# A change to a kernel

A Trainium2 kernel in Tile for eight cores. Each change is traced through the code before it is run; then its result is given, and at the end why.

## The inputs

From the reference program:

~~~python
D_MODEL = 1024
BATCH = 1
SEQ = 256
DEPTH = 1
HEAD_DIM = D_MODEL // 16
N_FOX_HEADS = 8
N_MOBA_HEADS = 8
FOX_WIDTH = N_FOX_HEADS * HEAD_DIM
MOBA_WIDTH = N_MOBA_HEADS * HEAD_DIM
IN_COLS = 3 * FOX_WIDTH + N_FOX_HEADS + 3 * MOBA_WIDTH + 2 * D_MODEL
Q_BLOCK = 128
MOBA_BLOCK = 256
MOBA_TOPK = 3
MOBA_Q_CHUNK = 32
PEER_HEADS = 8
PEER_N_KEYS = 128
PEER_N_EXPERTS = PEER_N_KEYS * PEER_N_KEYS
PEER_TOPK = 16
PEER_QUERY_DIM = 256
PEER_HALF = PEER_QUERY_DIM // 2
PEER_TOKEN_CHUNK = 128
EPS = 1e-6
NEG = -1e30
kernel_name = "hybrid_fox_moba_peer_adaln_block"
_drawn_inputs = setup_float32
def setup_float32(seed: int = 0) -> dict:
    key = jax.random.key(0)
    ks = jax.random.split(key, 20)
    D = D_MODEL
    nrm = lambda k, shape, s: jax.random.normal(k, shape, jnp.float32) * s
    return {
        "x": nrm(ks[0], (BATCH, SEQ, D), 1.0),
        "c": nrm(ks[1], (BATCH, D), 1.0),
        "w_ada": nrm(ks[2], (DEPTH, D, 6 * D), D ** -0.5),
        "b_ada": nrm(ks[3], (DEPTH, 6 * D), 0.02),
        "norm1_g": 1.0 + nrm(ks[4], (DEPTH, D), 0.05),
        "w_in": nrm(ks[5], (DEPTH, D, IN_COLS), D ** -0.5),
        "b_fgate": jnp.linspace(1.0, 4.0, N_FOX_HEADS, dtype=jnp.float32)[None, :] + nrm(ks[6], (DEPTH, N_FOX_HEADS), 0.1),
        "fox_q_g": 1.0 + nrm(ks[7], (DEPTH, HEAD_DIM), 0.05),
        "fox_k_g": 1.0 + nrm(ks[8], (DEPTH, HEAD_DIM), 0.05),
        "moba_q_g": 1.0 + nrm(ks[9], (DEPTH, HEAD_DIM), 0.05),
        "moba_k_g": 1.0 + nrm(ks[10], (DEPTH, HEAD_DIM), 0.05),
        "w_up_fox": nrm(ks[11], (DEPTH, FOX_WIDTH, D), FOX_WIDTH ** -0.5),
        "w_up_moba": nrm(ks[12], (DEPTH, MOBA_WIDTH, D), MOBA_WIDTH ** -0.5),
        "w_out": nrm(ks[13], (DEPTH, D, D), D ** -0.5),
        "norm2_g": 1.0 + nrm(ks[14], (DEPTH, D), 0.05),
        "w_peer_q": nrm(ks[15], (DEPTH, D, PEER_HEADS * PEER_QUERY_DIM), D ** -0.5),
        "peer_sub_keys": nrm(ks[16], (DEPTH, PEER_HEADS, 2, PEER_N_KEYS, PEER_HALF), PEER_HALF ** -0.5),
        "peer_u": nrm(ks[17], (DEPTH, PEER_N_EXPERTS, D), D ** -0.5),
        "peer_v": nrm(ks[18], (DEPTH, PEER_N_EXPERTS, D), (PEER_HEADS * PEER_TOPK) ** -0.5),
    }
def setup_float32(seed=0):
    import zlib
    import numpy as np
    out = dict(_drawn_inputs(seed))
    spreads = {}
    factors = {'b_ada': 3.555,
     'norm1_g': 3.81,
     'fox_q_g': 8.0,
     'fox_k_g': 8.0,
     'moba_q_g': 8.0,
     'moba_k_g': 8.0,
     'norm2_g': 7.963}
    for name, (base, spread) in spreads.items():
        noise = np.random.default_rng([zlib.crc32(name.encode()), seed]).standard_normal(out[name].shape)
        drawn = base * np.exp(spread * noise) if base else spread * noise
        out[name] = jnp.asarray(drawn.astype(out[name].dtype))
    for name, factor in factors.items():
        out[name] = (out[name] * factor).astype(out[name].dtype)
    return out
def setup_inputs():
    return {k: jnp.asarray(v).astype(jnp.bfloat16) for k, v in setup_float32(0).items()}
~~~

## The kernel

This version passes the check below.

~~~python
import concourse.bass as bass
from concourse import mybir
F32 = mybir.dt.float32
BF = mybir.dt.bfloat16
U32 = mybir.dt.uint32
AL = mybir.AluOpType
ACT = mybir.ActivationFunctionType
AX = mybir.AxisListType
GROUPS = [list(range(8))]
ALL = ("core_a", "core_b", "hbm")
def input_shard_spec():
    return {
        "c": (None, ALL),
        "w_ada": (None, ALL, None),
        "w_up_fox": (None, None, ALL),
        "w_up_moba": (None, None, ALL),
        "w_out": (None, ALL, None),
        "w_peer_q": (None, None, ALL),
        "peer_sub_keys": (None, ALL, None, None, None),
        "peer_u": (None, ALL, None),
        "peer_v": (None, ALL, None),
    }
def kernel(tc, ins, outs):
    nc = tc.nc
    V, S, P, T = nc.vector, nc.scalar, nc.gpsimd, nc.tensor
    mm = T.matmul
    def exchange(dst, src, pat, kind):
        with tc.collective(replica_groups=GROUPS, shared_outs=[dst], sems=1) as cc:
            (r,) = cc.sems
            inc = cc.remote_dma_broadcast_einops(dst, src, remote_sem=r, **{kind: pat})
            cc.wait_inc(r, inc, acquire=[dst])
    def gather(dst, src):
        exchange(dst, src, "R p f -> S p R f", "repeat")
    def alltoall(dst, src):
        exchange(dst, src, "R p S f -> S p R f", "rearrange")
    def dep(later, earlier, sync=True):
        cls = mybir.DependencyClass.Sync if sync else mybir.DependencyClass.NoSync
        tc.add_manual_dep(later.ins, earlier.ins.name, mybir.DependencyInfo(cls, mybir.DependencyReason.DATA),
                          reason="order")
    with tc.sbuf_pool(name="sb", bufs=1) as sb, tc.psum_pool(name="ps", bufs=6) as psp, \
            tc.psum_pool(name="pr", bufs=2) as psr:
        shared = {"xn": "s0", "ga": "s0", "wa2": "s2", "wt": "s2", "wa1": "s3", "gs0": "s3", "xT": "s4", "gs1": "s4",
                  "sq": "s5", "h2": "s5", "hh": "s6", "oa0": "s6", "hl": "s7", "oa1": "s7", "wg": "s8", "ob0": "s8",
                  "wi": "s9", "ob1": "s9", "ya": "s10", "yo_s": "s10", "xo_s": "s11", "yo_r": "s11"}
        def tile(name, shape, dt=F32):
            return sb.tile(shape, dt, name=name, tag=shared.get(name, name))
        def bank(name, dt=F32, pool=psp):
            n = 512 if dt == F32 else 1024
            return pool.tile([128, n], dt, name=name, tag="bank")
        last_act = [S.preload_act_table_set("natural_log_exp_and_others")]
        def act(*a, **k):
            i = S.activation(*a, **k)
            dep(i, last_act[0], sync=False)
            return i
        def switch(name, prev):
            i = S.preload_act_table_set(name)
            dep(i, prev, sync=False)
            last_act[0] = i
            return i
        win = ins["w_in"][0]
        cc_ = tile("cc", [128, 1], BF)
        S.dma_start(out=cc_[:], in_=ins["c"][0].rearrange("(p o) -> p o", o=1))
        xT = tile("xT", [128, 8, 256], BF)
        nc.sync.dma_start_transpose(out=xT[:], in_=ins["x"][0])
        wa1 = tile("wa1", [128, 2048], BF)
        nc.sync.dma_start(out=wa1[:], in_=ins["w_ada"][0, :, 0:2048])
        pid = nc.sync.partition_id()
        pidv = V.partition_id()
        vec = tile("vec", [72, 128], BF)
        V.memset(vec[64:72, :], 0.0)
        S.dma_start(out=vec[0:8, :], in_=ins["norm1_g"][0].rearrange("(k p) -> k p", p=128))
        S.dma_start(out=vec[8:16, :], in_=ins["norm2_g"][0].rearrange("(k p) -> k p", p=128))
        S.dma_start(out=vec[16:64, :], in_=ins["b_ada"][0].rearrange("(k p) -> k p", p=128))
        for row, lo, nm in ((64, 0, "fox_q_g"), (64, 64, "moba_q_g"), (65, 0, "fox_k_g"), (65, 64, "moba_k_g")):
            S.dma_start(out=vec[row:row + 1, lo:lo + 64], in_=ins[nm][:, :])
        brow = tile("brow", [128, 8], BF)
        V.memset(brow[:], 0.0)
        S.dma_start(out=brow[0:1, :], in_=ins["b_fgate"][:, :])
        wi = tile("wi", [128, 8, 392], BF)
        def load_wi(j, o):
            return nc.sync.dma_start(out=wi[:, :, j * 64:(j + 1) * 64],
                                     in_=win[:, bass.ds(pid * 64 + o, 64)].rearrange("(k p) c -> p k c", p=128))
        for j, o in enumerate((0, 1544, 512)):
            load_wi(j, o)
        ones_b = tile("ones_b", [128, 128], BF)
        V.memset(ones_b[:], 1.0)
        ident = tile("ident", [128, 128], BF)
        P.affine_select(out=ident[:], in_=ones_b[:], pattern=[[1, 128]], base=0, channel_multiplier=-1,
                        compare_op=AL.is_equal, fill=0.0)
        eps = tile("eps", [128, 1])
        V.memset(eps[:], 1e-6)
        bones = tile("bones", [128, 128])
        V.memset(bones[:], 0.0)
        V.memset(bones[0:64, 0:64], 1.0)
        V.memset(bones[64:128, 64:128], 1.0)
        ones_f = tile("ones_f", [128, 128])
        P.memset(ones_f[:], 1.0)
        identf = tile("identf", [128, 128])
        P.affine_select(out=identf[:], in_=ones_f[:], pattern=[[1, 128]], base=0, channel_multiplier=-1,
                        compare_op=AL.is_equal, fill=0.0)
        tri = tile("tri", [128, 256])
        P.memset(tri[:, 128:256], 1.0)
        P.affine_select(out=tri[:, 0:128], in_=ones_f[:], pattern=[[1, 128]], base=0, channel_multiplier=-1,
                        compare_op=AL.is_ge, fill=0.0)
        negm = tile("negm", [128, 128], BF)
        zer = tile("zer", [128, 128])
        P.memset(zer[:], 0.0)
        P.affine_select(out=negm[:], in_=zer[:], pattern=[[-1, 128]], base=0, channel_multiplier=1,
                        compare_op=AL.is_ge, fill=-1e30)
        slopes = tile("slopes", [128, 8])
        for r in range(8):
            P.memset(slopes[:, r:r + 1], 8.0 * 2.0 ** -(r + 1))
        alib = tile("alib", [128, 256], BF)
        kpos = tile("kpos", [1, 256])
        P.iota(kpos[:], pattern=[[1, 256]], base=0, channel_multiplier=0, allow_small_or_imprecise_dtypes=True)
        P.memset(alib[:], 0.0)
        iota = tile("iota", [128, 128, 16], BF)
        iok = tile("iok", [128, 16, 16], BF)
        P.iota(iota[:], pattern=[[1, 128], [0, 16]], base=0, channel_multiplier=0, allow_small_or_imprecise_dtypes=True)
        P.iota(iok[:], pattern=[[0, 16], [1, 16]], base=0, channel_multiplier=0, allow_small_or_imprecise_dtypes=True)
        ec = tile("ec", [128, 1])
        act(ec[:], cc_[:], ACT.Exp, scale=-1.0)
        V.tensor_scalar_add(ec[:], ec[:], 1.0)
        V.reciprocal(ec[:], ec[:])
        V.tensor_tensor(ec[:], ec[:], cc_[:], AL.mult)
        sc = tile("sc", [128, 2], BF)
        V.tensor_copy(sc[:, 0:1], ec[:])
        V.tensor_tensor(sc[:, 1:2], ec[:], sc[:, 0:1], AL.subtract)
        def modulation(name, w, n):
            pm = bank(f"pm{name}")
            for j in range(n):
                i_ = mm(pm[:, 2 * j:2 * j + 2], w[:, j * 128:(j + 1) * 128], sc[:], start=(j == 0), stop=(j == n - 1))
            mp = tile(f"mp{name}", [128, n])
            V.tensor_reduce(mp[:], pm[:, 0:2 * n].rearrange("p (j two) -> p j two", two=2), AX.X, AL.add)
            mg = tile(f"mg{name}", [128, 8, n])
            gather(mg[:], mp[:])
            m = tile(f"m{name}", [128, n])
            V.tensor_reduce(m[:], mg[:].rearrange("p r j -> p j r"), AX.X, AL.add)
            return m, i_
        m1, mod_mm = modulation("1", wa1, 16)
        for j, o in ((3, 2056), (4, 1024), (5, 2568)):
            i_ = load_wi(j, o)
            if j == 3:
                dep(i_, mod_mm)
        nc.sync.dma_start(out=wi[:, :, 384:392], in_=win[:, 1536:1544].rearrange("(k p) c -> p k c", p=128))
        sq = tile("sq", [128, 2, 8, 128], BF)
        xv = xT[:].rearrange("p k (b t) -> p b k t", b=2)
        V.tensor_tensor(sq[:, 0], xv[:, 0], xv[:, 0], AL.mult)
        act(sq[:, 1], xv[:, 1], ACT.Square)
        rst = tile("rst", [128, 2, 128])
        xn = tile("xn", [128, 2, 8, 128])
        for b in range(2):
            ps = bank(f"ssq{b}")
            for k in range(8):
                mm(ps[:, 0:128], ones_b[:], sq[:, b, k, :], start=(k == 0), stop=(k == 7))
            act(rst[:, b], ps[:, 0:128], ACT.Ln, scale=1.0 / 1024, bias=eps[:])
            act(rst[:, b], rst[:, b], ACT.Exp, scale=-0.5)
        V.tensor_tensor(xn[:, 0], xv[:, 0], rst[:, 0].unsqueeze(1).to_broadcast([128, 8, 128]), AL.mult)
        P.tensor_tensor(xn[:, 1], xv[:, 1], rst[:, 1].unsqueeze(1).to_broadcast([128, 8, 128]), AL.mult)
        pvt = bank("pvt", BF)
        T.transpose(pvt[:, 0:72], vec[:], ident[0:72, 0:72])
        vt = tile("vt", [128, 72])
        V.tensor_copy(vt[:], pvt[:, 0:72])
        gg = tile("gg", [128, 1])
        V.tensor_tensor(gg[:], vt[:, 64:65], vt[:, 65:66], AL.mult)
        bvt = vt[:, 16:64]
        a1 = tile("a1", [128, 8])
        V.tensor_tensor(a1[:], m1[:, 8:16], bvt[:, 8:16], AL.add)
        V.scalar_tensor_tensor(a1[:], a1[:], 1.0, vt[:, 0:8], AL.add, AL.mult)
        sh1 = tile("sh1", [128, 8])
        bhl = tile("bhl", [128, 8, 2], BF)
        V.tensor_tensor(sh1[:], m1[:, 0:8], bvt[:, 0:8], AL.add)
        V.tensor_copy(bhl[:, :, 0], sh1[:])
        V.tensor_tensor(bhl[:, :, 1], sh1[:], bhl[:, :, 0], AL.subtract)
        hh = tile("hh", [128, 2, 8, 128], BF)
        hl = tile("hl", [128, 2, 8, 128], BF)
        for b in range(2):
            for k in range(8):
                act(hh[:, b, k, :], xn[:, b, k, :], ACT.Copy, scale=a1[:, k:k + 1])
                V.scalar_tensor_tensor(hl[:, b, k, :], xn[:, b, k, :], a1[:, k:k + 1], hh[:, b, k, :], AL.mult, AL.subtract)
        uT = tile("uT", [128, 8, 2048], BF)
        def load_u(i):
            return nc.sync.dma_start_transpose(out=uT[:, :, i * 256:(i + 1) * 256],
                                               in_=ins["peer_u"][0, i * 256:(i + 1) * 256, :])
        for i in range(3):
            load_u(i)
        kT = tile("kT", [128, 256], BF)
        nc.sync.dma_start_transpose(out=kT[:].unsqueeze(1), in_=ins["peer_sub_keys"][0, 0].rearrange("a n c -> (a n) c"))
        wg = tile("wg", [128, 8, 2, 128], BF)
        for j in range(2):
            nc.sync.dma_start(out=wg[:, :, j, :],
                              in_=win[:, bass.ds(pid * 128 + 3080 + j * 1024, 128)].rearrange("(k p) c -> p k c", p=128))
        wup = tile("wup", [128, 8, 128], BF)
        nc.sync.dma_start(out=wup[0:64], in_=ins["w_up_fox"][0].rearrange("(h p) c -> p h c", p=64))
        nc.sync.dma_start(out=wup[64:128], in_=ins["w_up_moba"][0].rearrange("(h p) c -> p h c", p=64))
        wo = tile("wo", [128, 1024], BF)
        wq = tile("wq", [128, 8, 256], BF)
        wa2 = tile("wa2", [128, 4096], BF)
        vv = tile("vv", [128, 16, 1024], BF)
        def load_v(i, src="peer_v"):
            return nc.sync.dma_start(out=vv[:, 2 * i:2 * i + 2, :],
                                     in_=ins[src][0, i * 256:(i + 1) * 256, :].rearrange("(a p) d -> p a d", p=128))
        bcol = tile("bcol", [128, 3])
        fbias = tile("fbias", [128, 8])
        pbias = bank("pbias")
        for j in range(2):
            for k in range(8):
                mm(pbias[:, 2 * j:2 * j + 2], wi[:, k, j * 128:(j + 1) * 128], bhl[:, k, :],
                   start=(j == 0 and k == 0), stop=(j == 1 and k == 7))
        V.tensor_reduce(bcol[:, 0:2], pbias[:, 0:4].rearrange("p (j two) -> p j two", two=2), AX.X, AL.add)
        def value_bias():
            pvb = bank("pvb")
            for k in range(8):
                mm(pvb[:, 0:2], wi[:, k, 256:384], bhl[:, k, :], start=(k == 0), stop=False)
            for c in range(2):
                for k in range(8):
                    mm(pvb[:, 16:24], bhl[:, k, c:c + 1].to_broadcast([128, 128]), wi[:, k, 384:392], start=False, stop=False)
            mm(pvb[:, 16:24], ones_b[:], brow[:], start=False, stop=True)
            V.tensor_reduce(bcol[:, 2:3], pvb[:, 0:2], AX.X, AL.add)
            V.tensor_copy(fbias[:], pvb[:, 16:24])
        qkn = tile("qkn", [128, 2, 256])
        qkb = tile("qkb", [128, 2, 256])
        sqk = tile("sqk", [128, 2, 256])
        rqk = tile("rqk", [128, 2, 256])
        vs = tile("vs", [128, 2, 128], BF)
        fz = tile("fz", [128, 2])
        fa = tile("fa", [128, 2])
        lf = tile("lf", [128, 2])
        def project(b):
            pz = bank(f"pz{b}")
            for k in range(8):
                for j in range(2):
                    mm(pz[:, j * 128:(j + 1) * 128], wi[:, k, j * 128:(j + 1) * 128], hh[:, b, k, :],
                       start=(k == 0 and j == 0), stop=False)
            for k in range(8):
                for j in range(2):
                    mm(pz[:, j * 128:(j + 1) * 128], wi[:, k, j * 128:(j + 1) * 128], hl[:, b, k, :],
                       start=False, stop=(k == 7 and j == 1))
            for j in range(2):
                act(sqk[:, b, j * 128:(j + 1) * 128], pz[:, j * 128:(j + 1) * 128], ACT.Square, bias=bcol[:, j:j + 1])
            V.tensor_scalar(qkb[:, b, 0:128], pz[:, 0:128], bcol[:, 0:1], gg[:, 0:1], AL.add, AL.mult)
            V.tensor_scalar(qkb[:, b, 128:256], pz[:, 128:256], bcol[:, 1:2], None, AL.add)
            pn = bank(f"pn{b}")
            mm(pn[:, 0:256], bones[:], sqk[:, b], start=True, stop=True)
            act(rqk[:, b], pn[:, 0:256], ACT.Ln, scale=1.0 / 64, bias=eps[:])
            act(rqk[:, b], rqk[:, b], ACT.Exp, scale=-0.5)
            if b == 0:
                value_bias()
            pv = bank(f"pv{b}")
            for k in range(8):
                mm(pv[:, 0:136], hh[:, b, k, :], wi[:, k, 256:392], start=(k == 0), stop=False)
            for k in range(8):
                mm(pv[:, 128:136], hl[:, b, k, :], wi[:, k, 384:392], start=False, stop=(k == 7))
            o = slice(b, b + 1)
            V.tensor_tensor(fz[:, o], pv[:, bass.ds(pidv + 128, 1)], fbias[:, bass.ds(pidv, 1)], AL.add)
            V.scalar_tensor_tensor(fa[:, o], fz[:, o], -1.0, fz[:, o], AL.mult, AL.min)
            act(fa[:, o], fa[:, o], ACT.Exp)
            act(fa[:, o], fa[:, o], ACT.Ln, bias=1.0)
            V.tensor_scalar(fz[:, o], fz[:, o], 0.0, None, AL.min)
            V.tensor_tensor(lf[:, o], fa[:, o], fz[:, o], AL.subtract)
            V.tensor_scalar(lf[:, o], lf[:, o], 8.0, None, AL.mult)
            V.tensor_tensor(qkn[:, b], qkb[:, b], rqk[:, b], AL.mult)
            V.tensor_copy(vs[:, b], pv[:, 0:128])
        pb = tile("pb", [128, 2, 384], BF)
        pe = tile("pe", [128, 2, 384])
        pt = tile("pt", [128, 2, 384], BF)
        y_own = tile("y_own", [128, 2, 128], BF)
        ya = tile("ya", [128, 2, 8, 128], BF)
        rz = tile("rz", [128, 2, 2])
        def scores(q):
            c0, n = ((0, 128), (128, 256))[q]
            pss = [bank(f"s{q}{h}")[:, 0:n] for h in range(2)]
            mm(pss[1], ones_b[:], alib[:, 0:n], start=True, stop=False)
            mm(pss[0], lf[:, 0:1].to_broadcast([128, 128]), tri[:, 0:n], start=True, stop=False)
            if q:
                mm(pss[0][:, 128:256], lf[:, 1:2].to_broadcast([128, 128]), tri[:, 0:128], start=False, stop=False)
            mx = tile(f"mx{q}", [128, 2])
            for h in range(2):
                mm(pss[h][:, n - 128:n], ident[:], negm[:], start=False, stop=False)
            for h in range(2):
                r_ = slice(64 * h, 64 * h + 64)
                for kb in range(q + 1):
                    mm(pss[h][:, kb * 128:(kb + 1) * 128], qkn[r_, q, 0:128], qkn[r_, kb, 128:256],
                       start=False, stop=(kb == q))
                V.tensor_reduce(mx[:, h:h + 1], pss[h], AX.X, AL.max)
            nm = tile(f"nm{q}", [128, 2])
            V.tensor_scalar(nm[:], mx[:], -0.125, None, AL.mult)
            zs = tile(f"zs{q}", [128, 2])
            for h in range(2):
                act(pe[:, h, c0:c0 + n], pss[h], ACT.Exp, scale=0.125, bias=nm[:, h:h + 1],
                    accum_out=zs[:, h:h + 1])
            V.reciprocal(rz[:, q], zs[:])
            for h in range(2):
                V.tensor_scalar(pb[:, h, c0:c0 + n], pe[:, h, c0:c0 + n], rz[:, q, h:h + 1], None, AL.mult)
        def values(q):
            c0, n = ((0, 128), (128, 256))[q]
            ptp = bank(f"ptp{q}", BF)
            ptv = ptp[:, 0:2 * n].rearrange("p (h c) -> p h c", h=2)
            for h in range(2):
                for c in range(0, n, 128):
                    T.transpose(ptv[:, h, c:c + 128], pb[:, h, c0 + c:c0 + c + 128], ident[:])
            V.tensor_copy(pt[:, 0, c0:c0 + n], ptv[:, 0, :])
            S.copy(pt[:, 1, c0:c0 + n], ptv[:, 1, :])
            py = bank(f"py{q}")
            for h in range(2):
                r_ = slice(64 * h, 64 * h + 64)
                for kb in range(q + 1):
                    mm(py[r_, 0:128], vs[:, kb, r_], pt[:, h, c0 + kb * 128:c0 + (kb + 1) * 128],
                       start=(kb == 0), stop=(kb == q))
            i_ = V.tensor_scalar(y_own[:, q], py[:, 0:128], bcol[:, 2:3], None, AL.add)
            gather(ya[:, q], y_own[:, q])
            return i_
        def transpose_u(e):
            pu_ = bank(f"ut{e}", BF)
            for k in range(8):
                T.transpose(pu_[:, k * 128:(k + 1) * 128], vv[:, e, k * 128:(k + 1) * 128], ident[:])
            S.copy(uT[:, :, e * 128:(e + 1) * 128], pu_[:].rearrange("p (k c) -> p k c", k=8))
        sg = tile("sg", [128, 2, 256])
        gb = tile("gb", [128, 2])
        def gate_bias():
            pgb = bank("pgb")
            for j in range(2):
                for k in range(8):
                    mm(pgb[:, 2 * j:2 * j + 2], wg[:, k, j, :], bhl[:, k, :], start=(j == 0 and k == 0), stop=(j == 1 and k == 7))
            V.tensor_reduce(gb[:], pgb[:, 0:4].rearrange("p (j two) -> p j two", two=2), AX.X, AL.add)
        def gates(b):
            pg = bank(f"pg{b}")
            for j in range(2):
                for k in range(8):
                    mm(pg[:, j * 128:(j + 1) * 128], wg[:, k, j, :], hh[:, b, k, :], start=(j == 0 and k == 0),
                       stop=(j == 1 and k == 7))
            for j in range(2):
                V.tensor_scalar(sg[:, b, j * 128:(j + 1) * 128], pg[:, j * 128:(j + 1) * 128], gb[:, j:j + 1], -40.0,
                                AL.add, AL.max)
            act(sg[:, b], sg[:, b], ACT.Exp, scale=-1.0)
            act(sg[:, b], sg[:, b], ACT.Ln, bias=1.0)
            act(sg[:, b], sg[:, b], ACT.Exp, scale=-1.0)
        mxa = tile("mxa", [128, 2, 256])
        mix = tile("mix", [128, 2, 128], BF)
        xo_s = tile("xo_s", [128, 2, 8, 8, 16], BF)
        xo_r = tile("xo_r", [128, 2, 8, 128], BF)
        x2 = tile("x2", [128, 2, 8, 16])
        x2d = tile("x2d", [128, 2, 8, 16])
        sq2 = tile("sq2", [128, 2, 8, 16], BF)
        rs2 = tile("rs2", [128, 2, 16])
        xa2 = tile("xa2", [128, 2, 8, 16])
        h2o = tile("h2o", [128, 2, 8, 16], BF)
        h2 = tile("h2", [128, 2, 8, 128], BF)
        h2v = h2[:].rearrange("p b r (k t) -> p b k r t", k=8)
        def bc(ap):
            return ap.unsqueeze(2).to_broadcast([128, 8, 16])
        def sum_over_cores(name, rec):
            pr_ = bank(name)
            for r in range(8):
                i_ = mm(pr_[:, 0:128], ident[:], rec[:, r, :], start=(r == 0), stop=(r == 7))
            return pr_[:, 0:128], i_
        first_up = []
        def mixer(b):
            for j in range(2):
                pu = bank(f"pu{b}{j}")
                for h in range(8):
                    i_ = mm(pu[:, 0:128], wup[64 * j:64 * j + 64, h, :], ya[64 * j:64 * j + 64, b, h, :],
                            start=(h == 0), stop=(h == 7))
                first_up.append(i_)
                V.tensor_tensor(mxa[:, b, j * 128:(j + 1) * 128], sg[:, b, j * 128:(j + 1) * 128], pu[:, 0:128], AL.mult)
            V.tensor_tensor(mix[:, b], mxa[:, b, 0:128], mxa[:, b, 128:256], AL.add)
            for g in range(2):
                po = bank(f"xo{b}{g}")
                for i in range(4):
                    d = 4 * g + i
                    mm(po[:, i * 128:(i + 1) * 128], wo[:, d * 128:(d + 1) * 128], mix[:, b], start=True, stop=True)
                (V.tensor_copy if g else S.copy)(xo_s[:, b, :, 4 * g:4 * g + 4, :].rearrange("p s i t -> p i s t"),
                                                 po[:].rearrange("p (i s t) -> p i s t", i=4, s=8))
            alltoall(xo_r[:, b], xo_s[:, b].rearrange("p s i t -> p s (i t)"))
        def second_norm(b):
            red, first = sum_over_cores(f"xor{b}", xo_r[:, b])
            V.tensor_tensor(x2[:, b], red.rearrange("p (k t) -> p k t", k=8), bc(gate1), AL.mult)
            V.tensor_tensor(x2[:, b], x2[:, b], xo[:, b], AL.add)
            act(sq2[:, b], x2[:, b], ACT.Square)
            ps2 = bank(f"ssq2{b}")
            for k in range(8):
                mm(ps2[:, 0:16], ones_b[:], sq2[:, b, k, :], start=(k == 0), stop=(k == 7))
            act(rs2[:, b], ps2[:, 0:16], ACT.Ln, scale=1.0 / 1024, bias=eps[:])
            last_ln = act(rs2[:, b], rs2[:, b], ACT.Exp, scale=-0.5)
            V.tensor_tensor(xa2[:, b], x2[:, b], bc(a2[:]), AL.mult)
            V.tensor_tensor(xa2[:, b], xa2[:, b], rs2[:, b].unsqueeze(1).to_broadcast([128, 8, 16]), AL.mult)
            V.tensor_tensor(h2o[:, b], xa2[:, b], bc(shift2), AL.add)
            gather(h2[:, b], h2o[:, b].rearrange("p k t -> p (k t)"))
            return last_ln, first
        V.tensor_scalar(alib[0:1, :], kpos[:], slopes[0:1, bass.ds(pidv, 1)], None, AL.mult)
        xo = tile("xo", [128, 2, 8, 16])
        for b in range(2):
            V.tensor_copy(xo[:, b], xT[:, :, bass.ds(pidv * 16 + b * 128, 16)])
        project(0)
        project(1)
        scores(0)
        y_sent = values(0)
        dep(nc.sync.dma_start(out=wo[:], in_=ins["w_out"][0]), y_sent)
        nc.sync.dma_start(out=wa2[:], in_=ins["w_ada"][0, :, 2048:6144])
        scores(1)
        gate_bias()
        gates(0)
        y_sent = values(1)
        mixer(0)
        m2, _ = modulation("2", wa2, 32)
        V.tensor_tensor(m2[:], m2[:], bvt[:, 16:48], AL.add)
        gate1, shift2, scale2, gate2 = (m2[:, 8 * i:8 * i + 8] for i in range(4))
        a2 = tile("a2", [128, 8])
        V.scalar_tensor_tensor(a2[:], scale2, 1.0, vt[:, 8:16], AL.add, AL.mult)
        g2c = tile("g2c", [128, 1])
        V.tensor_copy(g2c[:], m2[:, bass.ds(pidv + 24, 1)])
        gates(1)
        dep(load_v(3, "peer_u"), first_up[0])
        nc.sync.dma_start(out=wq[:], in_=ins["w_peer_q"][0].rearrange("(k p) c -> p k c", p=128))
        mixer(1)
        dep(load_v(4, "peer_u"), first_up[2])
        transpose_u(6)
        transpose_u(7)
        _, first = second_norm(0)
        dep(load_v(5, "peer_u"), first)
        last_ln, first = second_norm(1)
        dep(load_v(6, "peer_u"), first)
        load_v(7, "peer_u")
        switch("gelu_apprx_tanh_and_others", last_ln)
        for b in range(2):
            alltoall(x2d[:, b], x2[:, b])
        for e in range(8, 12):
            transpose_u(e)
        qT = tile("qT", [128, 2, 256], BF)
        st = tile("st", [128, 2, 2, 16])
        it = tile("it", [128, 2, 2, 16], U32)
        itb = tile("itb", [128, 2, 2, 16], BF)
        tv = tile("tv", [128, 2, 16])
        tp = tile("tp", [128, 2, 16], U32)
        pkk = tile("pkk", [128, 2, 3, 16])
        cand = tile("cand", [128, 2, 16, 16])
        gz = tile("gz", [128, 2])
        nv = tile("nv", [128, 2])
        gx = tile("gx", [128, 2, 16])
        gd = tile("gd", [128, 2, 16])
        pab = tile("pab", [128, 2, 2, 16], U32)
        pabf = tile("pabf", [128, 2, 2, 16], BF)
        oh = tile("oh", [128, 2, 2, 16, 16], BF)
        pkT = tile("pkT", [16, 2, 3, 128], BF)
        pr = tile("pr", [128, 2, 3, 16], BF)
        def queries(b):
            p_ = bank(f"pqq{b}")
            for half in range(2):
                for k in range(8):
                    mm(p_[:, half * 128:(half + 1) * 128], wq[:, k, half * 128:(half + 1) * 128], h2v[:, b, k],
                       start=(k == 0), stop=(k == 7))
            S.copy(qT[:, :, b * 128:(b + 1) * 128], p_[:, 0:256].rearrange("p (h t) -> p h t", h=2))
            psc = bank(f"psc{b}", pool=psr)
            for half in range(2):
                mm(psc[:, half * 128:(half + 1) * 128], qT[:, half, b * 128:(b + 1) * 128],
                   kT[:, half * 128:(half + 1) * 128], start=True, stop=True)
            return psc
        def route_halves(b, psc):
            for half in range(2):
                o = psc[:, half * 128:(half + 1) * 128]
                w = tile(f"w{b}{half}", [128, 128])
                V.max(st[:, b, half, 0:8], o)
                V.match_replace(w[:], st[:, b, half, 0:8], o, -3e38)
                V.max(st[:, b, half, 8:16], w[:])
                V.max_index(it[:, b, half, 0:8], st[:, b, half, 0:8], o)
                V.max_index(it[:, b, half, 8:16], st[:, b, half, 8:16], w[:])
        def route(b):
            V.tensor_tensor(cand[:, b], st[:, b, 0, :].unsqueeze(2).to_broadcast([128, 16, 16]),
                            st[:, b, 1, :].unsqueeze(1).to_broadcast([128, 16, 16]), AL.add)
            V.tensor_copy(itb[:, b], it[:, b])
            cv_ = cand[:, b].rearrange("p a c -> p (a c)")
            w = tile(f"wc{b}", [128, 256])
            V.max(tv[:, b, 0:8], cv_)
            V.match_replace(w[:], tv[:, b, 0:8], cv_, -3e38)
            V.max(tv[:, b, 8:16], w[:])
            V.tensor_scalar(nv[:, b:b + 1], tv[:, b, 0:1], -0.5, None, AL.mult)
            act(gx[:, b], tv[:, b], ACT.Tanh, scale=0.5, bias=nv[:, b:b + 1])
            V.max_index(tp[:, b, 0:8], tv[:, b, 0:8], cv_)
            V.max_index(tp[:, b, 8:16], tv[:, b, 8:16], w[:])
            V.tensor_scalar(gd[:, b], gx[:, b], -1.0, 1.0, AL.mult, AL.add)
            V.reciprocal(gd[:, b], gd[:, b])
            V.scalar_tensor_tensor(gx[:, b], gx[:, b], 1.0, gd[:, b], AL.add, AL.mult)
            V.tensor_reduce(gz[:, b:b + 1], gx[:, b], AX.X, AL.add)
            V.reciprocal(gz[:, b:b + 1], gz[:, b:b + 1])
            V.tensor_scalar(pkk[:, b, 2, :], gx[:, b], gz[:, b:b + 1], None, AL.mult)
            V.tensor_scalar(pab[:, b, 0], tp[:, b], 4, None, AL.logical_shift_right)
            V.tensor_scalar(pab[:, b, 1], tp[:, b], 15, None, AL.bitwise_and)
            V.tensor_copy(pabf[:, b], pab[:, b])
            V.tensor_tensor(oh[:, b].rearrange("p h k a -> p (h k) a"),
                            pabf[:, b].rearrange("p h k -> p (h k)").unsqueeze(2).to_broadcast([128, 32, 16]),
                            iok[:, 0:1, :].to_broadcast([128, 32, 16]), AL.is_equal)
            V.tensor_tensor(oh[:, b], oh[:, b], itb[:, b].unsqueeze(2).to_broadcast([128, 2, 16, 16]), AL.mult)
            V.tensor_reduce(pkk[:, b, 0:2, :], oh[:, b], AX.X, AL.add)
        def send_routes(b):
            ppk = bank(f"ppk{b}", pool=psr)
            for v_ in range(3):
                T.transpose(ppk[0:16, v_ * 128:(v_ + 1) * 128], pkk[:, b, v_, :], identf[:])
            S.copy(pkT[:, b].rearrange("p v t -> p (v t)"), ppk[0:16, 0:384])
            exchange(pr[:, b], pkT[:, b], "R k v (S t) -> S (R k) v t", "rearrange")
        gr = tile("gr", [128, 2, 8, 16, 16], BF)
        hots = {}
        def one_hots(b):
            oa = tile(f"oa{b}", [128, 128, 16], BF)
            ob = tile(f"ob{b}", [128, 128, 16], BF)
            for dst, v_ in ((ob, 1), (oa, 0)):
                V.tensor_tensor(dst[:], pr[:, b, v_, :].unsqueeze(1).to_broadcast([128, 128, 16]), iota[:], AL.is_equal)
            V.tensor_tensor(ob[:], ob[:], pr[:, b, 2, :].unsqueeze(1).to_broadcast([128, 128, 16]), AL.mult)
            hots[b] = oa, ob
        def densify(b):
            oa, ob = hots[b]
            gs = tile(f"gs{b}", [128, 128, 16], BF)
            for g in range(4):
                pgm = bank(f"pgm{b}{g}")
                pgv = pgm[:].rearrange("p (i t) -> p i t", t=4)
                for t in range(4):
                    mm(pgv[:, :, t], ob[:, :, 4 * g + t], oa[:, :, 4 * g + t], start=True, stop=True)
                (V.tensor_copy if g % 2 else S.copy)(gs[:, :, 4 * g:4 * g + 4], pgv)
            alltoall(gr[:, b].rearrange("p r i t -> p r (i t)"), gs[:].rearrange("p (s i) t -> p s (i t)", s=8))
        ga = tile("ga", [128, 2, 16, 128], BF)
        wt = tile("wt", [128, 2, 16, 128], BF)
        yo_s = tile("yo_s", [128, 2, 8, 128], BF)
        yo_r = tile("yo_r", [128, 2, 8, 128], BF)
        def experts_a(b, g):
            pa = bank(f"pa{b}{g}")
            for i in range(4):
                e = 4 * g + i
                for k in range(8):
                    mm(pa[:, i * 128:(i + 1) * 128], uT[:, k, e * 128:(e + 1) * 128], h2v[:, b, k],
                       start=(k == 0), stop=(k == 7))
            act(ga[:, b, 4 * g:4 * g + 4].rearrange("p e t -> p (e t)"), pa[:], ACT.Gelu_apprx_tanh)
        def weigh(b):
            for e in range(0, 16, 4):
                V.tensor_tensor(wt[:, b, e:e + 4, :].rearrange("p e (r t) -> p e r t", r=8),
                                ga[:, b, e:e + 4].rearrange("p e (r t) -> p e r t", r=8),
                                gr[:, b, :, e:e + 4, :].rearrange("p r e t -> p e r t"), AL.mult)
        def experts_y(b, g):
            py_ = bank(f"yo{b}{g}")
            for e in range(16):
                for i in range(4):
                    d = 4 * g + i
                    mm(py_[:, i * 128:(i + 1) * 128], vv[:, e, d * 128:(d + 1) * 128], wt[:, b, e, :],
                       start=(e == 0 and i == 0), stop=(e == 15 and i == 3))
            for i in range(2):
                (V.tensor_copy if i else S.copy)(
                    yo_s[:, b, 4 * g + 2 * i:4 * g + 2 * i + 2, :].rearrange("p i t -> p (i t)"),
                    py_[:, 256 * i:256 * i + 256])
        def send_y(b):
            alltoall(yo_r[:, b], yo_s[:, b])
        def finish(b):
            red, _ = sum_over_cores(f"yor{b}", yo_r[:, b])
            o = tile(f"o{b}", [128, 128], BF)
            V.scalar_tensor_tensor(o[:], red, g2c[:, 0:1], x2d[:, b].rearrange("p r t -> p (r t)"), AL.mult, AL.add)
            pt_ = bank(f"pot{b}", BF)
            T.transpose(pt_[:, 0:128], o[:], ident[:])
            orow = tile(f"orow{b}", [128, 128], BF)
            V.tensor_copy(orow[:], pt_[:, 0:128])
            oall = tile(f"oall{b}", [128, 8, 128], BF)
            gather(oall[:], orow[:])
            nc.sync.dma_start(out=outs[0][0, b * 128:(b + 1) * 128, :], in_=oall[:].rearrange("p r d -> p (r d)"))
        psc0 = queries(0)
        experts_a(0, 0)
        psc1 = queries(1)
        route_halves(0, psc0)
        route(0)
        send_routes(0)
        experts_a(0, 1)
        experts_a(1, 0)
        for e in range(12, 16):
            transpose_u(e)
        for i in range(8):
            load_v(i)
        experts_a(0, 2)
        route_halves(1, psc1)
        one_hots(0)
        experts_a(0, 3)
        densify(0)
        route(1)
        send_routes(1)
        experts_a(1, 1)
        weigh(0)
        one_hots(1)
        experts_y(0, 0)
        densify(1)
        experts_y(0, 1)
        send_y(0)
        for g in range(2, 4):
            experts_a(1, g)
        weigh(1)
        experts_y(1, 0)
        finish(0)
        experts_y(1, 1)
        send_y(1)
        finish(1)
~~~

## The check

Each version is built for the chip and then run in the instruction-level simulator with its race detector on. The run must end, and the outputs must be finite and agree with the reference within bounds. A version can fail by a data race, a semaphore race, a deadlock, NaN or inf, wrong values, a read of memory that it has not written, or a refusal by the build. The simulator fills memory that was never written with NaN and refuses most reads of bytes that still belong to an earlier tile. Tile gives a tile its slot at its first write; tiles of one tag take their slots in the order in which the code first writes them, while other ready work may be reordered; a deadlock over slots is found when the kernel is built.

## Change 1, to the kernel above

~~~diff
--- before.py
+++ after.py
@@ -39,8 +39,8 @@
                           reason="order")
     with tc.sbuf_pool(name="sb", bufs=1) as sb, tc.psum_pool(name="ps", bufs=6) as psp, \
             tc.psum_pool(name="pr", bufs=2) as psr:
-        shared = {"xn": "s0", "ga": "s0", "wa2": "s2", "wt": "s2", "wa1": "s3", "gs0": "s3", "xT": "s4", "gs1": "s4",
-                  "sq": "s5", "h2": "s5", "hh": "s6", "oa0": "s6", "hl": "s7", "oa1": "s7", "wg": "s8", "ob0": "s8",
+        shared = {"wa2": "s2", "wt": "s2", "wa1": "s3", "gs0": "s3", "xr": "s4", "gs1": "s4",
+                  "junk": "s5", "h2": "s5", "hh": "s6", "oa0": "s6", "hl": "s7", "oa1": "s7", "wg": "s8", "ob0": "s8",
                   "wi": "s9", "ob1": "s9", "ya": "s10", "yo_s": "s10", "xo_s": "s11", "yo_r": "s11"}
         def tile(name, shape, dt=F32):
             return sb.tile(shape, dt, name=name, tag=shared.get(name, name))
@@ -58,30 +58,37 @@
             last_act[0] = i
             return i
         win = ins["w_in"][0]
+        last_load = []
+        def load(out, in_, after=None):
+            i = nc.sync.dma_start(out=out, in_=in_)
+            if last_load:
+                dep(i, last_load[-1], sync=False)
+            last_load.append(i)
+            if after is not None:
+                dep(i, after)
+            return i
         cc_ = tile("cc", [128, 1], BF)
         S.dma_start(out=cc_[:], in_=ins["c"][0].rearrange("(p o) -> p o", o=1))
-        xT = tile("xT", [128, 8, 256], BF)
-        nc.sync.dma_start_transpose(out=xT[:], in_=ins["x"][0])
-        wa1 = tile("wa1", [128, 2048], BF)
-        nc.sync.dma_start(out=wa1[:], in_=ins["w_ada"][0, :, 0:2048])
-        pid = nc.sync.partition_id()
-        pidv = V.partition_id()
         vec = tile("vec", [72, 128], BF)
         V.memset(vec[64:72, :], 0.0)
         S.dma_start(out=vec[0:8, :], in_=ins["norm1_g"][0].rearrange("(k p) -> k p", p=128))
         S.dma_start(out=vec[8:16, :], in_=ins["norm2_g"][0].rearrange("(k p) -> k p", p=128))
         S.dma_start(out=vec[16:64, :], in_=ins["b_ada"][0].rearrange("(k p) -> k p", p=128))
-        for row, lo, nm in ((64, 0, "fox_q_g"), (64, 64, "moba_q_g"), (65, 0, "fox_k_g"), (65, 64, "moba_k_g")):
-            S.dma_start(out=vec[row:row + 1, lo:lo + 64], in_=ins[nm][:, :])
+        xr = tile("xr", [128, 2, 1024], BF)
+        load(xr[:, 0], ins["x"][0, 0:128])
+        wa1 = tile("wa1", [128, 2048], BF)
+        load(wa1[:], ins["w_ada"][0, :, 0:2048])
+        load(xr[:, 1], ins["x"][0, 128:256])
+        pid = nc.sync.partition_id()
+        pidv = V.partition_id()
+        wi = tile("wi", [128, 8, 392], BF)
+        def load_wi(j, o, after=None):
+            return load(wi[:, :, j * 64:(j + 1) * 64],
+                        win[:, bass.ds(pid * 64 + o, 64)].rearrange("(k p) c -> p k c", p=128), after)
+        for j, o in enumerate((0, 1544)):
+            load_wi(j, o)
         brow = tile("brow", [128, 8], BF)
         V.memset(brow[:], 0.0)
-        S.dma_start(out=brow[0:1, :], in_=ins["b_fgate"][:, :])
-        wi = tile("wi", [128, 8, 392], BF)
-        def load_wi(j, o):
-            return nc.sync.dma_start(out=wi[:, :, j * 64:(j + 1) * 64],
-                                     in_=win[:, bass.ds(pid * 64 + o, 64)].rearrange("(k p) c -> p k c", p=128))
-        for j, o in enumerate((0, 1544, 512)):
-            load_wi(j, o)
         ones_b = tile("ones_b", [128, 128], BF)
         V.memset(ones_b[:], 1.0)
         ident = tile("ident", [128, 128], BF)
@@ -138,32 +145,44 @@
             V.tensor_reduce(m[:], mg[:].rearrange("p r j -> p j r"), AX.X, AL.add)
             return m, i_
         m1, mod_mm = modulation("1", wa1, 16)
+        load_wi(2, 512, after=mod_mm)
         for j, o in ((3, 2056), (4, 1024), (5, 2568)):
-            i_ = load_wi(j, o)
-            if j == 3:
-                dep(i_, mod_mm)
-        nc.sync.dma_start(out=wi[:, :, 384:392], in_=win[:, 1536:1544].rearrange("(k p) c -> p k c", p=128))
-        sq = tile("sq", [128, 2, 8, 128], BF)
-        xv = xT[:].rearrange("p k (b t) -> p b k t", b=2)
-        V.tensor_tensor(sq[:, 0], xv[:, 0], xv[:, 0], AL.mult)
-        act(sq[:, 1], xv[:, 1], ACT.Square)
-        rst = tile("rst", [128, 2, 128])
-        xn = tile("xn", [128, 2, 8, 128])
+            load_wi(j, o)
+        load(wi[:, :, 384:392], win[:, 1536:1544].rearrange("(k p) c -> p k c", p=128))
+        for row, lo, nm in ((64, 0, "fox_q_g"), (64, 64, "moba_q_g"), (65, 0, "fox_k_g"), (65, 64, "moba_k_g")):
+            load(vec[row:row + 1, lo:lo + 64], ins[nm][:, :])
+        load(brow[0:1, :], ins["b_fgate"][:, :])
+        junk = tile("junk", [128, 1024], BF)
+        rst = tile("rst", [128, 2])
+        xn = []
         for b in range(2):
-            ps = bank(f"ssq{b}")
-            for k in range(8):
-                mm(ps[:, 0:128], ones_b[:], sq[:, b, k, :], start=(k == 0), stop=(k == 7))
-            act(rst[:, b], ps[:, 0:128], ACT.Ln, scale=1.0 / 1024, bias=eps[:])
-            act(rst[:, b], rst[:, b], ACT.Exp, scale=-0.5)
-        V.tensor_tensor(xn[:, 0], xv[:, 0], rst[:, 0].unsqueeze(1).to_broadcast([128, 8, 128]), AL.mult)
-        P.tensor_tensor(xn[:, 1], xv[:, 1], rst[:, 1].unsqueeze(1).to_broadcast([128, 8, 128]), AL.mult)
+            o = slice(b, b + 1)
+            act(junk[:], xr[:, b], ACT.Square, accum_out=rst[:, o])
+            act(rst[:, o], rst[:, o], ACT.Ln, scale=1.0 / 1024, bias=eps[:])
+            act(rst[:, o], rst[:, o], ACT.Exp, scale=-0.5)
+            dgh = tile(f"dgh{b}", [128, 128], BF)
+            dgl = tile(f"dgl{b}", [128, 128], BF)
+            V.tensor_scalar(dgh[:], ident[:], rst[:, o], None, AL.mult)
+            V.scalar_tensor_tensor(dgl[:], ident[:], rst[:, o], dgh[:], AL.mult, AL.subtract)
+            for g in range(2):
+                px = bank(f"px{b}{g}")
+                for i in range(4):
+                    k = 4 * g + i
+                    for n_, dg in ((0, dgh), (1, dgl)):
+                        mm(px[:, i * 128:(i + 1) * 128], xr[:, b, k * 128:(k + 1) * 128], dg[:], start=(n_ == 0), stop=(n_ == 1))
+                    xn.append(px[:, i * 128:(i + 1) * 128])
         pvt = bank("pvt", BF)
-        T.transpose(pvt[:, 0:72], vec[:], ident[0:72, 0:72])
-        vt = tile("vt", [128, 72])
-        V.tensor_copy(vt[:], pvt[:, 0:72])
+        T.transpose(pvt[:, 0:64], vec[0:64, :], ident[0:64, 0:64])
+        vt = tile("vt", [128, 64])
+        V.tensor_copy(vt[:], pvt[:, 0:64])
+        bvt = vt[:, 16:64]
         gg = tile("gg", [128, 1])
-        V.tensor_tensor(gg[:], vt[:, 64:65], vt[:, 65:66], AL.mult)
-        bvt = vt[:, 16:64]
+        def gains():
+            pgt = bank("pgt", BF)
+            T.transpose(pgt[:, 0:2], vec[64:66, :], ident[64:66, 64:66])
+            V.tensor_copy(gt[:], pgt[:, 0:2])
+            V.tensor_tensor(gg[:], gt[:, 0:1], gt[:, 1:2], AL.mult)
+        gt = tile("gt", [128, 2])
         a1 = tile("a1", [128, 8])
         V.tensor_tensor(a1[:], m1[:, 8:16], bvt[:, 8:16], AL.add)
         V.scalar_tensor_tensor(a1[:], a1[:], 1.0, vt[:, 0:8], AL.add, AL.mult)
@@ -176,30 +195,28 @@
         hl = tile("hl", [128, 2, 8, 128], BF)
         for b in range(2):
             for k in range(8):
-                act(hh[:, b, k, :], xn[:, b, k, :], ACT.Copy, scale=a1[:, k:k + 1])
-                V.scalar_tensor_tensor(hl[:, b, k, :], xn[:, b, k, :], a1[:, k:k + 1], hh[:, b, k, :], AL.mult, AL.subtract)
+                act(hh[:, b, k, :], xn[8 * b + k], ACT.Copy, scale=a1[:, k:k + 1])
+                V.scalar_tensor_tensor(hl[:, b, k, :], xn[8 * b + k], a1[:, k:k + 1], hh[:, b, k, :], AL.mult, AL.subtract)
         uT = tile("uT", [128, 8, 2048], BF)
-        def load_u(i):
-            return nc.sync.dma_start_transpose(out=uT[:, :, i * 256:(i + 1) * 256],
-                                               in_=ins["peer_u"][0, i * 256:(i + 1) * 256, :])
-        for i in range(3):
-            load_u(i)
-        kT = tile("kT", [128, 256], BF)
-        nc.sync.dma_start_transpose(out=kT[:].unsqueeze(1), in_=ins["peer_sub_keys"][0, 0].rearrange("a n c -> (a n) c"))
+        xw = tile("xw", [32, 1024], BF)
+        for b in range(2):
+            load(xw[b * 16:(b + 1) * 16, :], ins["x"][0, bass.ds(pid * 16 + b * 128, 16)])
+        wup = tile("wup", [128, 8, 128], BF)
+        load(wup[0:64], ins["w_up_fox"][0].rearrange("(h p) c -> p h c", p=64))
+        load(wup[64:128], ins["w_up_moba"][0].rearrange("(h p) c -> p h c", p=64))
         wg = tile("wg", [128, 8, 2, 128], BF)
         for j in range(2):
-            nc.sync.dma_start(out=wg[:, :, j, :],
-                              in_=win[:, bass.ds(pid * 128 + 3080 + j * 1024, 128)].rearrange("(k p) c -> p k c", p=128))
-        wup = tile("wup", [128, 8, 128], BF)
-        nc.sync.dma_start(out=wup[0:64], in_=ins["w_up_fox"][0].rearrange("(h p) c -> p h c", p=64))
-        nc.sync.dma_start(out=wup[64:128], in_=ins["w_up_moba"][0].rearrange("(h p) c -> p h c", p=64))
+            load(wg[:, :, j, :], win[:, bass.ds(pid * 128 + 3080 + j * 1024, 128)].rearrange("(k p) c -> p k c", p=128))
         wo = tile("wo", [128, 1024], BF)
+        load(wo[:], ins["w_out"][0])
+        wa2 = tile("wa2", [128, 4096], BF)
+        load(wa2[:], ins["w_ada"][0, :, 2048:6144])
+        kr = tile("kr", [128, 2, 128], BF)
         wq = tile("wq", [128, 8, 256], BF)
-        wa2 = tile("wa2", [128, 4096], BF)
         vv = tile("vv", [128, 16, 1024], BF)
-        def load_v(i, src="peer_v"):
-            return nc.sync.dma_start(out=vv[:, 2 * i:2 * i + 2, :],
-                                     in_=ins[src][0, i * 256:(i + 1) * 256, :].rearrange("(a p) d -> p a d", p=128))
+        def load_v(i, after=None, src="peer_v"):
+            return load(vv[:, 2 * i:2 * i + 2, :],
+                        ins[src][0, i * 256:(i + 1) * 256, :].rearrange("(a p) d -> p a d", p=128), after)
         bcol = tile("bcol", [128, 3])
         fbias = tile("fbias", [128, 8])
         pbias = bank("pbias")
@@ -238,6 +255,8 @@
                        start=False, stop=(k == 7 and j == 1))
             for j in range(2):
                 act(sqk[:, b, j * 128:(j + 1) * 128], pz[:, j * 128:(j + 1) * 128], ACT.Square, bias=bcol[:, j:j + 1])
+            if b == 0:
+                gains()
             V.tensor_scalar(qkb[:, b, 0:128], pz[:, 0:128], bcol[:, 0:1], gg[:, 0:1], AL.add, AL.mult)
             V.tensor_scalar(qkb[:, b, 128:256], pz[:, 128:256], bcol[:, 1:2], None, AL.add)
             pn = bank(f"pn{b}")
@@ -314,7 +333,7 @@
             pu_ = bank(f"ut{e}", BF)
             for k in range(8):
                 T.transpose(pu_[:, k * 128:(k + 1) * 128], vv[:, e, k * 128:(k + 1) * 128], ident[:])
-            S.copy(uT[:, :, e * 128:(e + 1) * 128], pu_[:].rearrange("p (k c) -> p k c", k=8))
+            (V.tensor_copy if e in (1, 3, 5) else S.copy)(uT[:, :, e * 128:(e + 1) * 128], pu_[:].rearrange("p (k c) -> p k c", k=8))
         sg = tile("sg", [128, 2, 256])
         gb = tile("gb", [128, 2])
         def gate_bias():
@@ -369,9 +388,10 @@
                 for i in range(4):
                     d = 4 * g + i
                     mm(po[:, i * 128:(i + 1) * 128], wo[:, d * 128:(d + 1) * 128], mix[:, b], start=True, stop=True)
-                (V.tensor_copy if g else S.copy)(xo_s[:, b, :, 4 * g:4 * g + 4, :].rearrange("p s i t -> p i s t"),
+                i_ = (V.tensor_copy if g else S.copy)(xo_s[:, b, :, 4 * g:4 * g + 4, :].rearrange("p s i t -> p i s t"),
                                                  po[:].rearrange("p (i s t) -> p i s t", i=4, s=8))
             alltoall(xo_r[:, b], xo_s[:, b].rearrange("p s i t -> p s (i t)"))
+            return i_
         def second_norm(b):
             red, first = sum_over_cores(f"xor{b}", xo_r[:, b])
             V.tensor_tensor(x2[:, b], red.rearrange("p (k t) -> p k t", k=8), bc(gate1), AL.mult)
@@ -384,24 +404,36 @@
             last_ln = act(rs2[:, b], rs2[:, b], ACT.Exp, scale=-0.5)
             V.tensor_tensor(xa2[:, b], x2[:, b], bc(a2[:]), AL.mult)
             V.tensor_tensor(xa2[:, b], xa2[:, b], rs2[:, b].unsqueeze(1).to_broadcast([128, 8, 16]), AL.mult)
-            V.tensor_tensor(h2o[:, b], xa2[:, b], bc(shift2), AL.add)
+            done = V.tensor_tensor(h2o[:, b], xa2[:, b], bc(shift2), AL.add)
             gather(h2[:, b], h2o[:, b].rearrange("p k t -> p (k t)"))
-            return last_ln, first
+            return last_ln, first, done
+        xo = tile("xo", [128, 2, 8, 16])
+        kT = tile("kT", [128, 256], BF)
+        def own_tokens():
+            pw = bank("pw", BF)
+            for k in range(8):
+                T.transpose(pw[:, k * 32:(k + 1) * 32], xw[:, k * 128:(k + 1) * 128], ident[0:32, 0:32])
+            V.tensor_copy(xo[:].rearrange("p b k t -> p k b t"), pw[:, 0:256].rearrange("p (k b t) -> p k b t", k=8, b=2))
+        def keys():
+            pk_ = bank("pkt", BF)
+            for a in range(2):
+                T.transpose(pk_[:, a * 128:(a + 1) * 128], kr[:, a, :], ident[:])
+            S.copy(kT[:], pk_[:, 0:256])
+        project(0)
         V.tensor_scalar(alib[0:1, :], kpos[:], slopes[0:1, bass.ds(pidv, 1)], None, AL.mult)
-        xo = tile("xo", [128, 2, 8, 16])
-        for b in range(2):
-            V.tensor_copy(xo[:, b], xT[:, :, bass.ds(pidv * 16 + b * 128, 16)])
-        project(0)
         project(1)
         scores(0)
         y_sent = values(0)
-        dep(nc.sync.dma_start(out=wo[:], in_=ins["w_out"][0]), y_sent)
-        nc.sync.dma_start(out=wa2[:], in_=ins["w_ada"][0, :, 2048:6144])
+        load_v(0, y_sent, "peer_u")
         scores(1)
         gate_bias()
         gates(0)
         y_sent = values(1)
-        mixer(0)
+        load_v(1, y_sent, "peer_u")
+        own_tokens()
+        load_v(2, mixer(0), "peer_u")
+        transpose_u(0)
+        transpose_u(1)
         m2, _ = modulation("2", wa2, 32)
         V.tensor_tensor(m2[:], m2[:], bvt[:, 16:48], AL.add)
         gate1, shift2, scale2, gate2 = (m2[:, 8 * i:8 * i + 8] for i in range(4))
@@ -410,22 +442,21 @@
         g2c = tile("g2c", [128, 1])
         V.tensor_copy(g2c[:], m2[:, bass.ds(pidv + 24, 1)])
         gates(1)
-        dep(load_v(3, "peer_u"), first_up[0])
-        nc.sync.dma_start(out=wq[:], in_=ins["w_peer_q"][0].rearrange("(k p) c -> p k c", p=128))
-        mixer(1)
-        dep(load_v(4, "peer_u"), first_up[2])
-        transpose_u(6)
-        transpose_u(7)
-        _, first = second_norm(0)
-        dep(load_v(5, "peer_u"), first)
-        last_ln, first = second_norm(1)
-        dep(load_v(6, "peer_u"), first)
-        load_v(7, "peer_u")
+        load(wq[:], ins["w_peer_q"][0].rearrange("(k p) c -> p k c", p=128))
+        load(kr[:], ins["peer_sub_keys"][0, 0].rearrange("a n c -> n a c"))
+        load_v(3, mixer(1), "peer_u")
+        transpose_u(2)
+        transpose_u(3)
+        _, first, h2_done = second_norm(0)
+        load_v(4, h2_done, "peer_u")
+        transpose_u(4)
+        transpose_u(5)
+        last_ln, first, h2_done = second_norm(1)
+        load_v(5, h2_done, "peer_u")
         switch("gelu_apprx_tanh_and_others", last_ln)
-        for b in range(2):
-            alltoall(x2d[:, b], x2[:, b])
-        for e in range(8, 12):
+        for e in range(6, 8):
             transpose_u(e)
+        keys()
         qT = tile("qT", [128, 2, 256], BF)
         st = tile("st", [128, 2, 2, 16])
         it = tile("it", [128, 2, 2, 16], U32)
@@ -527,7 +558,7 @@
                 for k in range(8):
                     mm(pa[:, i * 128:(i + 1) * 128], uT[:, k, e * 128:(e + 1) * 128], h2v[:, b, k],
                        start=(k == 0), stop=(k == 7))
-            act(ga[:, b, 4 * g:4 * g + 4].rearrange("p e t -> p (e t)"), pa[:], ACT.Gelu_apprx_tanh)
+            return act(ga[:, b, 4 * g:4 * g + 4].rearrange("p e t -> p (e t)"), pa[:], ACT.Gelu_apprx_tanh)
         def weigh(b):
             for e in range(0, 16, 4):
                 V.tensor_tensor(wt[:, b, e:e + 4, :].rearrange("p e (r t) -> p e r t", r=8),
@@ -558,25 +589,39 @@
             gather(oall[:], orow[:])
             nc.sync.dma_start(out=outs[0][0, b * 128:(b + 1) * 128, :], in_=oall[:].rearrange("p r d -> p (r d)"))
         psc0 = queries(0)
-        experts_a(0, 0)
+        done = experts_a(0, 0)
+        load_v(6, done, "peer_u")
         psc1 = queries(1)
         route_halves(0, psc0)
         route(0)
+        for e in range(8, 10):
+            transpose_u(e)
+        done = experts_a(0, 1)
+        load_v(7, done, "peer_u")
         send_routes(0)
-        experts_a(0, 1)
-        experts_a(1, 0)
+        for b in range(2):
+            alltoall(x2d[:, b], x2[:, b])
+        for e in range(10, 12):
+            transpose_u(e)
+        done = experts_a(0, 2)
+        load_v(0, done)
+        load_v(1)
         for e in range(12, 16):
             transpose_u(e)
-        for i in range(8):
-            load_v(i)
-        experts_a(0, 2)
         route_halves(1, psc1)
         one_hots(0)
-        experts_a(0, 3)
+        done = experts_a(0, 3)
+        load_v(2, done)
+        load_v(3)
         densify(0)
         route(1)
         send_routes(1)
-        experts_a(1, 1)
+        done = experts_a(1, 0)
+        load_v(4, done)
+        load_v(5)
+        done = experts_a(1, 1)
+        load_v(6, done)
+        load_v(7)
         weigh(0)
         one_hots(1)
         experts_y(0, 0)
~~~

### Trace

1. Hunks in order.
   - The tag map drops `xn`/`ga`, `xT` and `sq`, and adds `xr` (s4) and `junk` (s5).
   - `load` chains the sync-queue loads and takes an optional `after`.
   - The front loads `x` as rows into `xr`; the gain rows and `brow` load later.
   - The norm uses `accum_out`, diagonals `dgh`/`dgl` and banks `px{b}{g}`, with `xn` a list of PSUM views.
   - `gains()` gets its own bank `pgt`, and `vt` shrinks to 64 columns.
   - `hh`/`hl` read PSUM.
   - `uT` is filled only by `transpose_u`; `xw` and `kr` replace the DMA transposes.
   - `own_tokens` and `keys` are added.
   - `mixer`, `second_norm` and `experts_a` return instructions.
   - The schedules of `load_v`, `transpose_u`, `experts_a(1, 0)` and the `x2d` exchange move.

2. Space. `ga` keeps 8192 bytes under its own tag. s4 stays 4096 and s5 stays 4096 (through `h2`). New are four diagonals of 256, `xw` 2048, `kr` 512 and `gt` 8. `rst` falls from 1024 to 8. Net growth is under 3 KiB. The large buffers `uT` and `vv` take 32 KiB each, and the rest sum to a total around 190,000 bytes against about 212,800. It fits.

3. Does `accum_out=rst[:, o]` hold the sum of squares? `xr[:, b]` is 128 tokens by 1024 features, so the free-axis sum is per token. The destination is fp32, and `zs` in `scores` is used the same way without a memset before it. The Trainium skill's page on ScalarE activation tables says the accumulator output adds fp32 results, so the bf16 `junk` does not round the sum. Ln with `scale=1.0 / 1024` and Exp with `scale=-0.5` give the reciprocal root in [128,1].

4. The diagonal product. `dgh` is ident·rst in bf16, and `dgl` is the remainder. For k=0, `mm(px[:, 0:128], xr[:, b, 0:128], dg[:])` gives [feature, token] = x·rst. Two terms keep about 16 bits, the grade at which `hh`+`hl` holds the value anyway. Off-diagonal terms are zero times finite x. `append` runs b, g, i, so b=0,k=0 is index 0, b=0,k=7 is 7 and b=1,k=5 is 13 = `8 * b + k`. The layout matches the old `xn`.

5. Can `start=(n_ == 0)` for i=1 damage i=0 in the same bank? The Trainium skill's PSUM page says `first_mm` clears the bank's bits and not its data. The i=0 group is finished (n_=1 issued) before i=1 starts, and matmuls run in order. Nothing later adds to columns 0:128, so the sums stay.

6. Reads of `px` by two engines. ACT reads `xn[8*b+k]` for `hh`, while VectorE reads the same bank for `hl`. ACT at k+1 could meet VectorE at k in one bank. Tile's bank tracker serializes same-bank accesses by two engines within a tensor, and these are one tile. Each `scalar_tensor_tensor` has one PSUM tensor, one SBUF tensor and a pointer scalar, so the one-PSUM-input limit holds.

7. Do the six `ps` slots lock up? First writes run pm1, px00, px01, px10, px11, pvt: six. The seventh is `pbias`, which takes pm1's slot after the reduce into `mp1`. The px banks wait for `a1`, which needs `m1` (pm1 plus the gather) and `vt` (pvt); none of these needs a seventh bank. Next comes `pz0`, after `hh[:, 0]` and `hl[:, 0]` are read out; `pgt` and `pn0` follow as banks free. `pgt` is released by the copy to `gt`. No wait points at a later tile.

8. `gains`. `vec[64:66]` and `ident[64:66, 64:66]` both start at partition 64, a legal row-group start, and the ident block is a 2x2 identity. The output is two bf16 columns, one aligned word, so the paired-write rule of 1- and 2-byte transposes is met. Rows 64 and 65 each get both 64-column halves from `load`, traced before. The call precedes the first read of `gg` in `qkb`. `pvt` reads rows 0:64 only, all written by 8+8+48 rows. The `brow` load precedes `value_bias`.

9. `own_tokens`. The loads put 16 rows at partitions 0 and 16; the greatest source row is 7·16+128+16 = 256, inside the tensor. `pid` is the sync register, used on sync. Transpose k writes columns 32k..32k+31 in order (b, t), and the copy views them as k, b, t into `xo`. Sixteen times two tokens match the old slices. It is called before either `second_norm`. Are old names left? No printed line still uses `xT`, `xv`, `load_u` or `sq`.

10. `keys`. `kr` is n, a, c; transposing each a gives [c, n] at columns 128a, equal to the old `kT`. `kr` is loaded before `keys()`, and `keys()` precedes `queries(0)`.

11. `vv` holds u and then v. Load i brings e = 2i, 2i+1. Transposes 0,1 follow load 0; 2,3 follow load 1; 4,5 load 2; 6,7 load 3; 8,9 load 4; 10,11 load 5; 12..15 loads 6 and 7. Is any `uT` strip read early? `experts_a(0,0)` needs 0..3, `(0,1)` 4..7, `(0,2)` 8..11 (10 and 11 printed just before) and `(0,3)` 12..15 (before `one_hots(0)`). All are traced earlier. Overwrites by `peer_v`: load 0 follows transposes 0,1 and load 6 follows 12..15; Tile tracks the write after read. `experts_y` comes after all eight v loads. Each of the (b, g) pairs still runs once, `(1,0)` being moved only.

12. Can the `load` chain close a cycle? Every `dep` points to an instruction traced earlier: `mod_mm`, `y_sent`, the returned copy of `mixer`, `h2_done`, the returned activation. The destinations `wi`, `wg` and `wa2` are first holders of their tags, so none of them waits for a slot. `load_v(7)` of u waits for `experts_a(0, 1)`, which needs strips 4..7 from loads 2 and 3, earlier in the chain. The order is acyclic.

13. Tags and the moved exchange. `junk` ends at the second Square, and `h2` begins after the second norm. `xr` ends at the px matmuls, long before `gs1`. `h2` is a remote destination on s5, and the collective declares it in `shared_outs`. The `x2d` exchange is traced alike on every core, reads `x2` after both norms, and finishes before `finish`. In `psr`, psc0 and psc1 are followed by ppk0, which needs only psc0 read by `route_halves(0)`; ppk1 comes after `route_halves(1)`.

14. Table sets: the gelu switch depends on `last_ln`, whose data passes through every gate and score activation; `act` chains later ones behind the switch. VectorE copies for e = 1, 3, 5 read PSUM bf16 and write SBUF, which is legal.

15. Weighing: no fault follows. The riskiest new access is the long-lived read of `px` by ACT and VectorE, closed by `act(hh[:, b, k, :], xn[8 * b + k], ...)` using one tracked tile per bank, with six slots sufficing. The forecast is that the version passes.

Verdict before the run: it passes the check (chance of passing: 86 in 100).

### Result

The version passed the check.

## Why change 1 passed

A near version read memory that it had not written, or went out of bounds:

~~~text
concourse.bass_interp.WorkerFailure: Worker process crashed during simulation: 1 (exit code 1), 2 (exit code 1), 3 (exit code 1), 4 (exit code 1), 5 (exit code 1), 6 (exit code 1), 7 (exit code 1), 8 (exit code 1)
Worker 1 raised RuntimeError: Attempt to read data for sbuf tensor gg_266 (id: 38) accessed memory that's uninitialized
(The other workers' errors are in this exception's `raised`, and on stderr.)
~~~

From that version to this one:

~~~diff
--- before.py
+++ after.py
@@ -256,4 +256,6 @@
             for j in range(2):
                 act(sqk[:, b, j * 128:(j + 1) * 128], pz[:, j * 128:(j + 1) * 128], ACT.Square, bias=bcol[:, j:j + 1])
+            if b == 0:
+                gains()
             V.tensor_scalar(qkb[:, b, 0:128], pz[:, 0:128], bcol[:, 0:1], gg[:, 0:1], AL.add, AL.mult)
             V.tensor_scalar(qkb[:, b, 128:256], pz[:, 128:256], bcol[:, 1:2], None, AL.add)
@@ -420,5 +422,4 @@
         project(0)
         V.tensor_scalar(alib[0:1, :], kpos[:], slopes[0:1, bass.ds(pidv, 1)], None, AL.mult)
-        gains()
         project(1)
         scores(0)
~~~

The place most easily broken is the product of gains. The change takes `gg` out of the front, where one transpose of `vec` fed it, and computes it in `gains()`, a function that writes nothing until it is called.

Its first reader is `V.tensor_scalar(qkb[:, b, 0:128], pz[:, 0:128], bcol[:, 0:1], gg[:, 0:1], AL.add, AL.mult)` in `project(0)`. What keeps it right is `if b == 0:` with `gains()` just above that line: the transpose into `pgt`, the copy to `gt` and the multiply into `gg` are all traced before the read, so Tile orders the read after the write.

The near version called `gains()` after `project(0)`. The read was then traced ahead of any write, so no dependency on a writer existed, and the simulator reported `sbuf tensor gg_266` as "uninitialized".

The deciding rule comes from the code and the message: Tile derives dependencies from the traced order, and a read traced before any write of its tile waits for none; where no other tile has used the bytes, as with `gg`, it finds them never written. The inputs of `gains()` are in place too: the four gain-row loads into `vec[64:66]` are traced before `project(0)`.

On a chip. No chip run of this version is shown, and a pass in the simulator leaves that open.

The trace in hindsight. Step 8 decided it: "The call precedes the first read of `gg` in `qkb`."

Step 12 gives an incomplete list at "Every `dep` points to an instruction traced earlier: `mod_mm`, `y_sent`, the returned copy of `mixer`, `h2_done`, the returned activation": the list omits `last_load[-1]`, and `act` and `switch` also add deps; these too point backwards, so the graph stays acyclic.

Step 2 is too low at "around 190,000 bytes": without padding, the printed shapes sum to about 201,500 bytes per partition, which is still under about 212,800. Its "Net growth is under 3 KiB" holds: 8192 for `xn` and `ga` shared becomes 8192 for `ga` alone, 1024 + 2048 + 512 + 8 = 3592 is added and 1016 + 32 = 1048 is removed (`rst` and `vt`), net 2544, which is under 3072.

Step 9 is off by one at "the greatest source row is 7·16+128+16 = 256": 256 is the exclusive end of the slice, and the last row read is 255.

Step 14 is false at "whose data passes through every gate and score activation": `last_ln` is the result of `second_norm(1)`, while `gates(0)` and `scores(0)` feed only `mixer(0)` and `second_norm(0)`. No `dep` call ties those activations to the switch either; the `switch` line is the same as in the kernel above, which passed.

The pass settles the space and slot doubts.

To carry over. When a computation is moved into a function so that its inputs can load later, find the first traced read of its result and check that the call stands before it, and that the input loads stand before the call.
